# A change to a kernel

A Trainium2 kernel in raw Bass. Each change is traced through the code before it is run; then its result is given, and at the end why.

## The inputs

From the reference program:

~~~python
D_MODEL = 1024
BATCH = 1
SEQ = 256
DEPTH = 2
DEC_BATCH = 8
DEC_SEQ = 1
PAST_LEN = 1024
PAGE_SIZE = 128
N_ATTN_LAYERS = (DEPTH + 1) // 2
N_SSM_LAYERS = DEPTH // 2
RMS_EPS = 1e-6
MLA_HEADS = 16
QK_NOPE = 64
QK_ROPE = 32
V_DIM = 64
Q_RANK = 384
KV_RANK = 256
MLA_IN = Q_RANK + KV_RANK + QK_ROPE
ROPE_THETA = 10000.0
ATTN_SCALE = (QK_NOPE + QK_ROPE) ** -0.5
Q_BLOCK = 128
D_INNER = 2 * D_MODEL
SSM_HEAD_DIM = 64
SSM_HEADS = D_INNER // SSM_HEAD_DIM
SSM_GROUPS = 4
D_STATE = 128
CONV_W = 4
CONV_DIM = D_INNER + 2 * SSM_GROUPS * D_STATE
SSM_IN = D_INNER + CONV_DIM + SSM_HEADS
SSD_CHUNK = 128
DT_MIN = 0.001
DT_MAX = 0.1
D_FF = 2816
N_EXPERTS = 8
TOP_K = 2
D_FF_EXPERT = 2816
kernel_name = 'hybrid_mla_mamba2_moe_adaln_step'
F32 = jnp.float32
~~~

## The kernel

This version passes the check below. Parts that the changes do not touch are left out, as marked.

~~~python
from contextlib import ExitStack
import concourse.bass as bass
from concourse import mybir
F32 = mybir.dt.float32
I32 = mybir.dt.int32
ALU = mybir.AluOpType
ACT = mybir.ActivationFunctionType
AX = mybir.AxisListType.X
ds = bass.ds
P = 128
D = 1024
DC = D // P
TP = 256
NB = 8
T = TP + NB
TOKS = [(0, 128), (128, 128), (256, NB)]
EPS = 1e-6
H = 16
NOPE, ROPE, VD = 64, 32, 64
QK = NOPE + ROPE
QR, KVR = 384, 256
QC, KC = QR // P, KVR // P
SCALE = QK ** -0.5
PAST, PAGE = 1024, 128
NPG = PAST // PAGE
DI = 2048
IC = DI // P
SH, SP_, SG, SN = 32, 64, 4, 128
HG = SH // SG
# ... lines 30 to 33 left out
NE = 8
CAPH, CAPL = 128, 64
CAPS = CAPH + CAPL
ROUNDS = -(-T // CAPH)
NP = NE // 2
# ... lines 39 to 49 left out
    order = []
# ... lines 51 to 64 left out
    before = len(range(t % MS, MOE, NS)) if t % MS < NS else 0
# ... lines 66 to 68 left out
C_ID, C_ONE, C_U, C_UX, C_CAUSAL, C_IOTA = 0, 128, 256, 384, 512, 640
# ... lines 70 to 73 left out
C_SEL = C_TIE + NE
C_TOK = C_SEL + 9
C_ALL = C_TOK + 3
V_BADA, V_GMIX, V_GFFN = 0, 96, 112
# ... lines 78 to 83 stand in the diff
    return 16 * (n // NS + 1)
def ada1_pairs(h):
    return range(h * 12 // H, (h + 1) * 12 // H)
def build(nc, a, o):
    ctx = ExitStack()
    def sb(name, shape, dt=F32, c=None):
        return (c or ctx).enter_context(nc.sbuf_tensor(name, shape, dt))
    def sem(name):
        return ctx.enter_context(nc.semaphore(name))
    bank = [ctx.enter_context(nc.psum_tensor(f"bank{i}", [P, 512], F32)) for i in range(8)]
# ... lines 94 to 101 left out
    small = sb("small", [P, DC, NB])
    eps = sb("eps", [P, 2])
    ring = sb("ring", [P, NS, SLOT])
    ident = cst[:, C_ID:C_ID + P]
    ones = cst[:, C_ONE:C_ONE + P]
# ... lines 107 to 115 left out
    wkvb = sb("wkvb", [P, KC, 2 * D], c=c1)
    latcache = sb("latcache", [P, 4, NPG, KVR + ROPE], c=c1)
    wqb = latcache[:, 0:2, :, :].rearrange("p a b c -> p (a b c)")[:, 0:QC * H * QK].rearrange(
# ... lines 119 to 151 left out
    pages = sb("pages", [1, NB * NPG], I32, c=c1)
# ... lines 153 to 155 left out
    c2 = ExitStack()
    actT = sb("actT", [P, FC, T], c=c2)
# ... lines 158 to 163 stand in the diff
    convbuf = sb("convbuf", [P, 4 * (3 + T) + 2 * TP], c=c3)
    raw = convbuf[:, 0:4 * (3 + T)].rearrange("p (u t) -> p u t", u=4)
    acc = convbuf[:, 4 * (3 + T):].rearrange("p (u t) -> p u t", u=2)
    coff = convbuf[:, 0:8 * P].rearrange("p (u q t) -> p u q t", u=2, q=4)
    ecum = convbuf[:, 8 * P:12 * P].rearrange("p (q t) -> p q t", q=4)
    stT = sb("stT", [P, CVC, NB, 3], c=c3)
    usbuf = sb("usbuf", [P, CVC, 3 + 3 * NB], c=c3)
    usv = usbuf[:, :, :].rearrange("p c t -> p (c t)")
    tail = usv[:, 0:CVC * (3 + NB)].rearrange("p (c t) -> p c t", c=CVC)
    usy = usv[:, CVC * (3 + NB):CVC * (3 + 2 * NB)].rearrange("p (c t) -> p c t", c=CVC)
    ust = usv[:, CVC * (3 + 2 * NB):].rearrange("p (c t) -> p c t", c=CVC)
    btok = usv[:, 0:2 * P].rearrange("p (t n) -> p t n", t=2)
    cbT = usv[:, 2 * P:4 * P].rearrange("p (t n) -> p t n", t=2)
    dtbuf = sb("dtbuf", [P, 3, T], c=c3)
    dtw, dta, dtb = (dtbuf[:, i, :] for i in range(3))
    hin = dtbuf[:, :, :].rearrange("p i t -> p (i t)")[:, 0:512]
    dtT = sb("dtT", [P, T], c=c3)
# ... lines 181 to 187 stand in the diff
    segs = sb("segs", [P, 32 * P], c=c3)
# ... lines 189 to 195 stand in the diff
    st = sb("st", [P, 2, IC, SN], c=c3)
    wide = sb("wide", [P, 4 * T], c=c3)
    uout = wide[:, 0:8 * SN].rearrange("p (c n) -> p c n", c=8)
# ... lines 199 to 209 stand in the diff
    comb = sb("comb", [P, 3, NE], c=c4)
    slotix = sb("slotix", [P, 3, NE], c=c4)
    r1 = sb("r1", [P, 3], c=c4)
    r2 = sb("r2", [P, 3], c=c4)
    cnt = sb("cnt", [P, NE], c=c4)
# ... lines 215 to 238 left out
    yeH = sb("yeH", [P, D], c=c4)
    yeL = sb("yeL", [P, D], c=c4)
    ringx = sb("ringx", [P, MS - NS, SLOT], c=c4)
    hrow = nc.dram_tensor("hrow", [T, D], F32, kind="Internal").ap()
    hgrow = sb("hgrow", [P, 2, D], c=c4)
    rowix = [sb(f"rowix{i}", [P, 1], I32, c=c4) for i in range(2)]
# ... lines 245 to 258 stand in the diff
      heads_copied heads_turned lora_products lora_scalar lora_vector osamp_copied router_done start_in
      start_turned weights_ready zeroed""".split()
    s = {name: sem(name) for name in names}
    ring_ready = [sem(f"ring_ready{i}") for i in range(NS)]
# ... lines 263 to 269 stand in the diff
    wg0 = a["ffn_w_gate"][0].rearrange("(c p) n -> p c n", p=P)
    wu0 = a["ffn_w_up"][0].rearrange("(c p) n -> p c n", p=P)
# ... lines 272 to 299 left out
    def _(sp):
        def fill(slot, dst, src):
            sp.dma_start(dst, src).then_inc(ring_ready[slot], 16)
        def fill8(n, dst_cols, src, extra=0):
            sp.wait_ge(s["units"], extra * 2 + unit(n - NS))
            fill(n % NS, slot8(n)[:, 0:src.shape[1], 0:dst_cols], src)
        def ada(layer, base, first, last):
            for j in range(2 * (last - first)):
                n = base + j
                if n >= NS:
                    sp.wait_ge(s["units"], unit(n - NS))
                col = 512 * (first + j // 2)
                fill(n % NS, slot4(n), wada[layer, :, 4 * (j % 2):4 * (j % 2) + 4, col:col + 512])
        sp.dma_start(cn[0:1, :], a["c_prompt"]).then_inc(s["start_in"], 16)
        sp.dma_start(cn[1:9, :], a["c_sample"]).then_inc(s["start_in"], 16)
        sp.dma_start(cst[:], a["consts"]).then_inc(s["start_in"], 16)
        sp.dma_start(vn[0:96, 0, :], a["b_ada"].rearrange("l (r p) -> (l r) p", p=P)).then_inc(s["vecs_in"], 16)
        sp.dma_start(vn[96:112, 0, :], a["norm_mix_g"].rearrange("l (r p) -> (l r) p", p=P)).then_inc(s["vecs_in"], 16)
        sp.dma_start(vn[112:128, 0, :], a["norm_ffn_g"].rearrange("l (r p) -> (l r) p", p=P)).then_inc(s["vecs_in"], 16)
        sp.dma_start(vn[0:96, 1, :], a["ssm_conv_w"][0].rearrange("k (r p) -> (k r) p", p=P)).then_inc(s["vecs_in"], 16)
        sp.dma_start(vn[96:120, 1, :], a["ssm_conv_b"][0].rearrange("(r p) -> r p", p=P)).then_inc(s["vecs_in"], 16)
        sp.dma_start(vn[120:128, 1, :], a["norm_final_g"].rearrange("(r p) -> r p", p=P)).then_inc(s["vecs_in"], 16)
        sp.dma_start(vn[0:3, 2, :], a["mla_q_norm_g"][0].rearrange("(r p) -> r p", p=P)).then_inc(s["vecs_in"], 16)
        sp.dma_start(vn[3:5, 2, :], a["mla_kv_norm_g"][0].rearrange("(r p) -> r p", p=P)).then_inc(s["vecs_in"], 16)
        sp.dma_start(vn[5:21, 2, :], a["ssm_norm_g"][0].rearrange("(r p) -> r p", p=P)).then_inc(s["vecs_in"], 16)
        sp.dma_start(xn[:, 0:2, :], a["x_prompt"][0].rearrange("(c p) d -> p c d", p=P)).then_inc(s["x_in"], 16)
        sp.dma_start(xn[0:NB, 2, :], a["x_sample"].rearrange("b s d -> (b s) d")).then_inc(s["x_in"], 16)
        ada(0, ADA0, 0, 4)
        for j, w in enumerate((256, 256, 160)):
            fill8(IN0 + j, w, win0[:, :, 256 * j:256 * j + w])
        ada(0, ADAR, 4, 12)
# ... lines 331 to 337 stand in the diff
            load_pages(sp, b, lat_of(b), rope_of(b))
        sp.wait_ge(s["olat_group"], 2)
        with sp.Fori(0, 2) as i:
            for j in range(4):
                for w, src in enumerate((wg0, wu0)):
                    fill8(GU + 2 * j + w, 256, src[:, :, ds(i * 1024 + 256 * j, 256)], i * NS)
        for j in range(8, 11):
            for w, src in enumerate((wg0, wu0)):
# ... lines 346 to 355 left out
        for j in range(8):
            n = WOUT + j
            sp.wait_ge(s["units"], unit(n - NS))
            fill(n % NS, ring[:, n % NS, :].rearrange("p (c n) -> p c n", c=IC), wout_d[:, :, P * j:P * (j + 1)])
        sp.wait_ge(s["router_done"], 4)
        rounds = sp.value_load(rnd[0:1, 0:1], min_val=1, max_val=ROUNDS)
        with sp.Fori(0, rounds) as r:
            for p in range(NP):
                expert = {"heavy": sp.value_load(ids[0:1, p:p + 1], min_val=0, max_val=NE - 1),
                          "light": sp.value_load(ids[0:1, NP + p:NP + p + 1], min_val=0, max_val=NE - 1)}
                for tile in MOE_TILES[p * (MT // NP):(p + 1) * (MT // NP)]:
                    _, who, kind, g, i = tile
# ... lines 368 to 372 left out
                    else:
                        rows = SLOT // width
                        src = (mg if kind == "gate" else mu)[ds(e, 1), :, rows * i:rows * (i + 1), f0:f0 + width]
                    sp.wait_ge(s["moe_used"], r * MT + (t + 1))
                    sp.dma_start(moe_slot(t).rearrange("p (c n) -> p c n", c=rows),
                                 src.rearrange("a p c n -> (a p) c n")).then_inc(moe_ready[t % MS], 16)
    @block.gpsimd
# ... lines 380 to 395 stand in the diff
                g.wait_ge(s["ada_turned"], 24)
            if b == 0:
# ... lines 398 to 406 left out
                g.dma_start(o[5][0].rearrange("b s r -> (b s) r"), ltok[0:NB, 2, KVR:]).then_inc(s["out_done"], 16)
        g.wait_ge(s["out_done"], 64)
# ... lines 409 to 416 stand in the diff
            g.dma_start(st[:, b], sview[b]).then_inc(st_loaded[b], 16)
        g.dma_start(o[9][0][:, 0:2, :], a["state_conv"][0][:, 1:3, :]).then_inc(s["out_done"], 16)
# ... lines 419 to 437 stand in the diff
        g.wait_ge(s["rows_out"], 48)
        g.wait_ge(s["router_done"], 4)
# ... lines 440 to 449 left out
        for t in range(2):
            g.wait_ge(s["yout_scalar"], t + 1)
            g.wait_ge(s["rows_copied"], DC + 6 + t + 1)
            g.dma_start(o[0][0, t * P:(t + 1) * P, :], yout[:, t, :]).then_inc(s["out_done"], 16)
        g.wait_ge(s["yout_scalar"], 3)
        g.wait_ge(s["rows_copied"], DC + 9)
# ... lines 456 to 458 left out
    def _(pe):
        mm = pe.matmul
        def tile_ready(n, more=0):
            pe.wait_ge(ring_ready[n % NS], more + ready_value(n))
        def square_sum(k, c):
            pe.wait_ge(s["sq_ready"], k * DC + c + 1)
            mm(bank[SQUARES[k]][:, 0:T], ones, squares(k, c), start=c == 0, stop=c == DC - 1).then_inc(s["ss_ready"], 1)
# ... lines 466 to 492 left out
        def ada_turn(u, out, copied):
            pe.wait_ge(s["ada_copied"], copied)
            for q in range(4):
                m = mm(out[q], adaS[:, u, q * P:(q + 1) * P], cst[:, C_SEL:C_SEL + 9], start=True, stop=True)
            m.then_inc(s["ada_turned"], 1)
        for c in range(DC):
            square_sum(0, c)
        pe.wait_ge(s["cond_silu"], 1)
# ... lines 501 to 524 left out
        for b_, c_, n_ in ((6, QC, KC), (5, 0, QC)):
            for k in range(n_):
# ... lines 527 to 533 stand in the diff
            for k in range(KC):
# ... lines 535 to 538 left out
        for t, (t0, tn) in enumerate(TOKS):
# ... lines 540 to 634 left out
        for g_ in range(2):
# ... lines 636 to 762 left out
        for c in (DC - 2, DC - 1):
# ... lines 764 to 770 stand in the diff
                m = pe.transpose(bank[4 + n][:, 24 * c:24 * c + 24], stn[:, cc * P:(cc + 1) * P], ident[0:24, 0:24])
# ... lines 772 to 774 left out
        for k in range(DC):
            m = mm(bank[6][0:SH, 0:T], slot8(DTW)[:, k, 0:SH], hT[:, k, :], start=k == 0, stop=k == DC - 1)
# ... lines 777 to 798 left out
        pe.wait_ge(s["us_silu"], 1)
        for n in range(2):
            if n == 0:
                pe.wait_ge(s["tail_copied"], 6)
            for q in range(4):
                m = pe.transpose(bank[4 + n][0:NB, q * P:(q + 1) * P], bcT[:, 4 * n + q, TP:T], ident)
            m.then_inc(s["heads_turned"], 1)
        pe.wait_ge(s["weights_ready"], 2)
        W17 = 2 * NB + 1
        for h in range(SH):
            m = mm(bank[7][(h % 2) * 64:(h % 2) * 64 + 64, W17 * (h // 2):W17 * (h // 2 + 1)], ident[0:SH, h:h + 1].to_broadcast([SH, 64]),
                   exr[0:SH, :], start=True, stop=True)
        m.then_inc(s["heads_turned"], 1)
# ... lines 812 to 826 stand in the diff
                if t == 0 and g_ > 0:
                    pe.wait_ge(s["y_ready"], 2 * g_)
                for q in range(4):
# ... lines 830 to 836 stand in the diff
            for t in range(2):
                m = mm(bank[7][:, (2 + t) * P:(3 + t) * P], bcT[:, g_, t * P:(t + 1) * P], bcT[:, SG + g_, t * P:(t + 1) * P], start=True, stop=True)
# ... lines 839 to 853 left out
            mm(bank[7][:, :], btok[:, 0, :], xdt[:, 2, :], start=True, stop=True).then_inc(s["hin_done"], 1)
            pe.wait_ge(s["hin_copied"], g_ + 1)
# ... lines 856 to 859 left out
            m.then_inc(s["hlast_done"], 1)
            for half in range(2):
                pe.wait_ge(s["seg_ready"], 4 * g_ + 2 * half + 2)
                pe.wait_ge(s["coff_ready"], 2 * g_ + half + 1)
                b_ = bank[4 + half]
                for q in range(4):
# ... lines 866 to 869 left out
                    mm(b_[rows, c0_:c0_ + P], xdt[:, 0, x0], gseg[:, half, 0, q, :], start=True, stop=True, skip_group_check=True)
# ... lines 871 to 889 stand in the diff
                m = mm(bank[4 + t][0:tn, 0:NE], hT[:, k, t0:t0 + tn], wr[:, k, :], start=k == 0, stop=k == DC - 1)
# ... lines 891 to 893 left out
        for n in range(6):
            t, half = n // 2, n % 2
            tn = TOKS[t][1]
            if n >= 4:
                pe.wait_ge(s["rows_copied"], DC + n - 3)
# ... lines 899 to 901 left out
            m.then_inc(s["rows_turned"], 1)
# ... lines 903 to 913 left out
        pe.wait_ge(s["rows_copied"], DC + 6)
# ... lines 915 to 1043 left out
        for n in range(6):
# ... lines 1045 to 1052 left out
            m.then_inc(s["rows_turned"], 1)
    @block.scalar
    def _(act):
        f = act.activation
        def square(k, c):
            if k == 1 and c >= QC + KC:
                act.wait_ge(s["ss_ready"], k * DC + c - (QC + KC) + 1)
            f(squares(k, c), xT[:, c, :], ACT.Square).then_inc(s["sq_ready"], 1)
        def deviation(k):
            act.wait_ge(s["ss_ready"], (k + 1) * DC)
            f(rvar[:], bank[SQUARES[k]][:, 0:T], ACT.Sqrt, scale=1.0 / D, bias=eps[:, 0:1]).then_inc(s["std_ready"], 1)
        def shift_in(k, layer, shift):
            for c in range(DC):
                act.wait_ge(s["h_scaled"], k * (DC + 1) + c + 2)
                f(hT[:, c, 0:TP], hT[:, c, 0:TP], ACT.Identity, bias=mod[:, layer, shift * DC + c, 0:1]).then_inc(s["h_ready"], 1)
# ... lines 1068 to 1073 stand in the diff
                    act.wait_ge(s["rows_copied"], c + 1)
                square(k, c)
# ... lines 1076 to 1079 left out
        f(scT[:, :, 0:9], bank[4][:, 0:9 * DC].rearrange("p (c n) -> p c n", c=DC), ACT.Silu).then_inc(s["cond_silu"], 1)
        norm_act(0, 0, 0)
        for m in range(6):
            act.wait_ge(s["units"], unit(IN0 + m // 2, m % 2))
            if m < 5:
                f(projT[:, m, :], bank[m % 4][:, 0:T], ACT.Copy).then_inc(s["in0_copied"], 1)
            else:
                f(krT[64:96, 0, :], bank[m % 4][64:96, 0:T], ACT.Copy).then_inc(s["in0_copied"], 1)
        act.wait_ge(s["in0_copied"], 6)
        f(hT[:, 0:5, :], projT[:], ACT.Square).then_inc(s["lora_scalar"], 1)
        for i, (b_, width) in enumerate(((6, KVR), (5, QR))):
            act.wait_ge(s["lora_products"], 2 + i)
            f(hT[:, b_, :], bank[b_][:, 0:T], ACT.Sqrt, scale=1.0 / width, bias=eps[:, 0:1]).then_inc(s["lora_scalar"], 1)
        for n in range(4):
            act.wait_ge(s["v_done"], n + 1)
            f(vtok[:, n // 2, 512 * (n % 2):512 * (n % 2 + 1)], bank[n][:], ACT.Copy).then_inc(s["v_copied"], 1)
        for h in range(H):
            act.wait_ge(s["q_done"], h + 1)
            f(qT[0:QK, h, :], bank[h % 2][0:QK, 0:T], ACT.Copy).then_inc(s["q_copied"], 1)
            act.wait_ge(s["k_done"], h + 1)
            f(kT[0:NOPE, h, :], bank[2][64 * (h % 2):64 * (h % 2) + NOPE, 0:TP], ACT.Copy).then_inc(s["k_copied"], 1)
# ... lines 1101 to 1103 left out
            f(wkT[:, h % 2, :], bank[6][0:NOPE, 0:KVR], ACT.Copy).then_inc(s["wk_copied"], 1)
# ... lines 1105 to 1120 left out
        for g_ in range(2):
            for j in range(4):
# ... lines 1123 to 1128 left out
                for n in range(4):
                    c, half, i = n // 2, n % 2, 4 * b + n
                    act.wait_ge(s["lat_turned"], i + 1)
                    f(latT[:, b % 2, c, 512 * half:512 * (half + 1)], bank[4 + i % 2][:], ACT.Copy).then_inc(s["lat_copied"], 1)
# ... lines 1133 to 1137 left out
            f(sampP[:, PAST:PAST + NB], s8[:], ACT.Exp, bias=nm1[:], scale=SCALE, accum_out=ssum3[:, 2:3]).then_inc(s["samp_exp"], 1)
# ... lines 1139 to 1153 left out
        for c in range(CVC):
# ... lines 1155 to 1159 left out
            f(raw[:, c % 4, 3:3 + T], bank[c % 4][:, 0:T], ACT.Copy).then_inc(s["conv_copied"], 1)
# ... lines 1161 to 1163 left out
        def z_act(n0, n1):
            for n in range(n0, n1):
# ... lines 1166 to 1172 stand in the diff
        f(dtT[0:SH, :], dta[0:SH, :], ACT.Ln).then_inc(s["dt_scalar"], 1)
        z_act(0, 2)
        act.wait_ge(s["weights_ready"], 1)
        f(feat[0:SH, 2:5, :], feat[0:SH, 2:5, :], ACT.Exp).then_inc(s["feat_exp"], 1)
        z_act(2, 4)
        act.wait_ge(s["us_ready"], 1)
        f(xcT[:, :, TP:T], usy[:, 0:IC, :], ACT.Silu)
        f(bcT[:, :, TP:T], usy[:, IC:CVC, :], ACT.Silu).then_inc(s["us_silu"], 1)
        act.wait_ge(s["heads_copied"], 3)
        f(expd[:, :, NB:2 * NB], expd[:, :, NB:2 * NB], ACT.Exp).then_inc(s["us_silu"], 1)
        for g_ in range(SG):
            for n in range(4 * g_, 4 * g_ + 4):
# ... lines 1185 to 1188 left out
                if n % 2:
                    if n > 1:
                        act.wait_ge(s["coff_ready"], n // 2)
                    f(ecum, bank[6][:].rearrange("p (q t) -> p q t", q=4), ACT.Exp).then_inc(s["ecum_exp"], 1)
            act.wait_ge(s["hin_done"], g_ + 1)
            f(hin, bank[7][:], ACT.Copy).then_inc(s["hin_copied"], 1)
            act.wait_ge(s["hlast_done"], g_ + 1)
            if g_:
                act.wait_ge(s["hlast_out"], 16 * g_)
            f(hout, bank[7][:].rearrange("p (q n) -> p q n", q=4), ACT.Copy).then_inc(s["hlast_copied"], 1)
            act.wait_ge(s["hlast_copied"], g_ + 1)
            act.dma_start(o[6][0, 0, HG * g_:HG * (g_ + 1)].rearrange("(q j) p n -> (j p) q n", j=2), hout).then_inc(s["hlast_out"], 16)
            z_act(*Z_BEHIND[g_])
            act.wait_ge(s["zy_ready"], g_ + 1)
# ... lines 1203 to 1213 stand in the diff
        f(eps[:, 1:2], eps[:, 0:1], ACT.Exp)
        act.wait_ge(s["router_done"], 1)
        f(prob[:], rt[0][:], ACT.Exp).then_inc(s["rt_exp"], 1)
        for n in range(6):
            t, half = n // 2, n % 2
            tn = TOKS[t][1]
            act.wait_ge(s["rows_turned"], DC + n + 1)
            f(htok[0:tn, t, 512 * half:512 * (half + 1)], bank[n % 4][0:tn, :], ACT.Copy).then_inc(s["rows_copied"], 1)
        act.wait_ge(s["router_done"], 4)
        rounds = act.value_load(rnd[0:1, 0:1], min_val=1, max_val=ROUNDS)
        def gathered(n):
            for i in range(4):
                act.wait_ge(s["gathered"], n * 4 + (i + 1))
                f(hg[:, 2 * i:2 * i + 2, :], bank[i % 2][:, 0:2 * CAPS].rearrange("p (j t) -> p j t", j=2), ACT.Copy).then_inc(s["hg_ready"], 1)
        with act.Fori(0, rounds) as r:
            for p in range(NP):
# ... lines 1230 to 1232 left out
                for g, (_, width) in enumerate(GROUPS):
# ... lines 1234 to 1240 left out
                    f(turnH[:, 0:width // P, :], bank[3][:, 0:width].rearrange("p (q t) -> p q t", t=P), ACT.Copy).then_inc(s["moe_copied"], 1)
                act.wait_ge(s["moe_used"], r * MT + moe_done(p, "heavy", "down", NG - 1))
                for half in range(2):
                    f(yeH[:, 512 * half:512 * (half + 1)], bank[4 + half][:], ACT.Copy).then_inc(s["ye_ready"], 1)
                act.wait_ge(s["moe_used"], r * MT + moe_done(p, "light", "down", NG - 1))
                for half in range(2):
                    f(yeL[:, 512 * half:512 * (half + 1)], bank[6 + half][:], ACT.Copy).then_inc(s["ye_ready"], 1)
# ... lines 1248 to 1257 left out
    def _(v):
        steps = [0]
        def link(ins):
            steps[0] += 1
            ins.then_inc(s["dve_step"], 1)
            v.wait_ge(s["dve_step"], steps[0])
# ... lines 1264 to 1298 left out
        v.tensor_copy(vec[:], bank[5][:, 0:V_ALL]).then_inc(s["ada_copied"], 2)
        for c in range(DC):
            v.wait_ge(s["rows_turned"], c + 1)
            v.tensor_copy(xT[:, c, :], bank[c % 4][:, 0:T]).then_inc(s["rows_copied"], 1)
# ... lines 1303 to 1308 left out
            v.tensor_copy(adaS[:, q % 2, :], bank[4 + q % 2][:]).then_inc(s["ada_copied"], 1)
# ... lines 1310 to 1312 left out
        for i, (b_, c0_, c1_) in enumerate(((6, QC, QC + KC), (5, 0, QC))):
            v.wait_ge(s["lora_scalar"], 2 + i)
            link(v.reciprocal(hT[:, b_, :], hT[:, b_, :]))
            for c in range(c0_, c1_):
                ins = v.scalar_tensor_tensor(out=projT[:, c, :], in0=projT[:, c, :], scalar=vec[:, V_QG + c:V_QG + c + 1],
# ... lines 1318 to 1339 left out
                v.tensor_copy(adaS[:, (h // 2) % 2, :], bank[3][:]).then_inc(s["ada_copied"], 1)
# ... lines 1341 to 1365 left out
                v.tensor_copy(adaS[:, p % 2, :], bank[3 + 4 * (p % 2)][:]).then_inc(s["ada_copied"], 1)
# ... lines 1367 to 1374 left out
        for g_ in range(2):
# ... lines 1376 to 1393 left out
            for n in range(3):
                v.wait_ge(s["samp_pt_turned"], 3 * g_ + n + 1)
                if n < 2:
                    ins = v.tensor_copy(sampPT[:, 4 * n:4 * n + 4, :], bank[4 + n][:].rearrange("p (q t) -> p q t", q=4))
                else:
                    ins = v.tensor_copy(sampPT[0:NB, NPG, :], bank[6][0:NB, 0:P])
# ... lines 1400 to 1410 left out
        with v.Fori(0, FC // 2) as j:
            for q in range(2):
                v.wait_ge(s["gate_silu"], j * 2 + (q + 1))
                v.wait_ge(s["units"], j * 4 + unit(GU + 1, q))
                v.tensor_tensor(actT[:, ds(j * 2 + q, 1), :], sgate[:, q:q + 1, :], bank[2 + q][:, 0:T].unsqueeze(1), ALU.mult).then_inc(s["act_ready"], 1)
# ... lines 1416 to 1433 left out
            v.scalar_tensor_tensor(out=a_, in0=r_[:, 3:3 + TP], scalar=w[3], in1=a_, op0=ALU.mult, op1=ALU.add).then_inc(s["conv_summed"], 1)
        v.wait_ge(s["conv_summed"], CVC)
# ... lines 1436 to 1442 stand in the diff
        v.wait_ge(s["dt_scalar"], 1)
        v.tensor_scalar(A, B_, 1.0, None, ALU.add).then_inc(s["dt_vector"], 1)
# ... lines 1445 to 1461 left out
        v.tensor_scalar(feat[0:SH, 3, :], feat[0:SH, 2, :], e1, None, ALU.add).then_inc(s["weights_ready"], 1)
        v.tensor_copy(exr[0:SH, 0:NB], L[:, TP:T])
        v.tensor_copy(exr[0:SH, NB:2 * NB], X[:, TP:T])
        v.tensor_copy(exr[0:SH, 2 * NB:], hp_[0:SH, 2:3]).then_inc(s["weights_ready"], 1)
# ... lines 1466 to 1468 left out
        v.tensor_tensor(feat[0:SH, 4, :], feat[0:SH, 4, :], feat[0:SH, 1, :], ALU.mult).then_inc(s["weights_ready"], 1)
# ... lines 1470 to 1476 left out
            v.wait_ge(s["tail_turned"], n + 1)
            v.tensor_copy(cvtok[0:3 + NB, 512 * n:512 * (n + 1)], bank[4 + n % 2][0:3 + NB, :]).then_inc(s["tail_copied"], 1)
# ... lines 1479 to 1513 stand in the diff
            if hv == 0:
# ... lines 1515 to 1520 stand in the diff
            for t in range(2):
                v.wait_ge(s["xt_turned"], 2 * g_ + t + 1)
                src = bank[4 + t][:].rearrange("p (h x) -> p h x", h=HG)
                for slot, kind in (((0, 0), (2, 2), (3, 3)) if t == 0 else ((1, 1), (4, 4))):
                    ins = v.tensor_tensor(xdt[:, slot, :].rearrange("p (h x) -> p h x", h=HG), src,
                                          bc(wtok[:, kind, HG * g_:HG * (g_ + 1)], [P, HG, SP_]), ALU.mult)
            ins.then_inc(s["xdt_ready"], 1)
# ... lines 1528 to 1531 left out
            def seg(n):
# ... lines 1533 to 1536 left out
                for q in range(4):
                    hh = HG * g_ + 4 * half + q
                    ins = v.tensor_scalar(dseg[:, n % 2, q, :], bank[6][:, q * P:(q + 1) * P], wtok[:, 5 + t, hh:hh + 1], 0.0,
                                          ALU.subtract, ALU.min)
                ins.then_inc(s["seg_min"], 1)
            def weigh(n):
# ... lines 1543 to 1545 left out
                if t:
                    v.wait_ge(s["ecum_exp"], n // 2 + 1)
                    v.tensor_tensor(coff[:, half], ecum, mid(bcT[:, SG + g_, P:TP], 4), ALU.mult).then_inc(s["coff_ready"], 1)
# ... lines 1549 to 1564 stand in the diff
                    c = 4 * g_ + 2 * half + q
                    ins = v.scalar_tensor_tensor(out=xcT[:, c, 0:TP], in0=xcT[:, c, 0:TP], scalar=expd[:, c, 2 * NB:2 * NB + 1],
                                                 in1=bank[4 + half][:, q * TP:(q + 1) * TP], op0=ALU.mult, op1=ALU.add)
# ... lines 1568 to 1594 stand in the diff
        v.memset(sgL[:], 0.0).then_inc(s["moe_act"], 1)
# ... lines 1596 to 1600 left out
        for t, (_, tn) in enumerate(TOKS):
            ins = v.tensor_copy(rt[1][0:tn, t, :], bank[4 + t][0:tn, 0:NE])
# ... lines 1603 to 1617 left out
        link(v.scalar_tensor_tensor(out=rt[2][:], in0=rt[1][:], scalar=-2.0, in1=prob[:], op0=ALU.mult, op1=ALU.add))
# ... lines 1619 to 1629 left out
        link(v.scalar_tensor_tensor(out=keys[:], in0=bank[7][:, 3 * NE:4 * NE], scalar=float(NE), in1=cst[:, C_TIE:C_TIE + NE],
                                    op0=ALU.mult, op1=ALU.add))
# ... lines 1632 to 1646 left out
        for rows, t0, t1 in ((P, 0, 2), (NB, 2, 3)):
            ins = v.tensor_scalar(slotix[0:rows, t0:t1, :], slotix[0:rows, t0:t1, :], -1.0, None, ALU.add)
# ... lines 1649 to 1654 left out
        def picks(p):
            for t, (t0, tn) in enumerate(TOKS):
                v.tensor_scalar(pick[0:tn, t, 0:CAPH], iota[0:tn], slots[0:tn, t, p:p + 1], None, ALU.is_equal)
                ins = v.tensor_scalar(pick[0:tn, t, CAPH:CAPS], iota[0:tn, 0:CAPL], slots[0:tn, t, NP + p:NP + p + 1], None, ALU.is_equal)
            ins.then_inc(s["pick_ready"], 1)
        def weighted(p):
            for t, (t0, tn) in enumerate(TOKS):
                v.tensor_scalar(pickw[0:tn, t, 0:P], iota[0:tn], slots[0:tn, t, p:p + 1], combs[0:tn, t, p:p + 1], ALU.is_equal, ALU.mult)
                ins = v.tensor_scalar(pickw[0:tn, t, P:2 * P], iota2[0:tn], slots[0:tn, t, NP + p:NP + p + 1],
# ... lines 1664 to 1715 left out
            v.tensor_copy(yout[0:tn, t, 512:1024], bank[(3 + t) % 4][0:tn, :]).then_inc(s["rows_copied"], 1)
# ... lines 1717 to 1761 left out
~~~

## The check

Each version is built for the chip and then run in the instruction-level simulator with its race detector on. The run must end, and the outputs must be finite and agree with the reference within bounds. A version can fail by a data race, a semaphore race, a deadlock, NaN or inf, wrong values, a read of memory that it has not written, or a refusal by the build. The simulator fills memory that was never written with NaN and refuses most reads of bytes that still belong to an earlier tile.

## Change 1, to the kernel above

~~~diff
--- before.py
+++ after.py
@@ -78,6 +78,7 @@
 V_CW, V_CB, V_GFIN = 128, 224, 248
 V_QG, V_KVG, V_SNG = 256, 259, 261
 V_ALL = 277
+RENEW = [NB - 2, NB - 1] + list(range(NB - 2))
 def unit(n, q=1):
     return 2 * n + q + 1
 def ready_value(n):
@@ -158,6 +159,7 @@
     sgate = sb("sgate", [P, 2, T], c=c2)
     c2.close()
     c3 = ExitStack()
+    wr = sb("wr", [P, DC, NE], c=c3)
     xcT = sb("xcT", [P, IC, T], c=c3)
     bcT = sb("bcT", [P, 2 * SG, T], c=c3)
     sz = sb("sz", [P, IC, T], c=c3)
@@ -181,7 +183,8 @@
     dtA = sb("dtA", [P, T], c=c3)
     hp_ = sb("hp_", [P, 4], c=c3)
     feat = sb("feat", [P, 7, P], c=c3)
-    wtok = sb("wtok", [P, 7, SH], c=c3)
+    wtok = sb("wtok", [P, 8, SH], c=c3)
+    bcdot = wtok[:, 7, :].rearrange("p (g b) -> p g b", g=SG)
     exr = sb("exr", [P, 2 * NB + 1], c=c3)
     expd = sb("expd", [P, IC, 2 * NB + 1], c=c3)
     xdt = sb("xdt", [P, 5, 512], c=c3)
@@ -189,7 +192,6 @@
     dseg = segs[:, 0:8 * P].rearrange("p (u q t) -> p u q t", u=2, q=4)
     eseg = segs[:, 8 * P:16 * P].rearrange("p (u q t) -> p u q t", u=2, q=4)
     gseg = segs[:, 16 * P:32 * P].rearrange("p (u v q t) -> p u v q t", u=2, v=2, q=4)
-    outn = segs[:, 0:2 * T].rearrange("p (u t) -> p u t", u=2)
     cvtok = segs[0:3 + NB, 0:CVC * P]
     hout = stT[:, :, :, :].rearrange("p c b k -> p (c b k)")[:, 0:4 * P].rearrange("p (q n) -> p q n", q=4)
     bctok = sb("bctok", [NB, D], c=c3)
@@ -199,11 +201,17 @@
     ysT = sb("ysT", [P, IC, NB], c=c3)
     xds = sb("xds", [P, IC, NB], c=c3)
     stn = sz[:, :, :].rearrange("p c t -> p (c t)")[0:3 * NB, 0:CVC * P]
-    sqi = wide[:, :].rearrange("p (c t) -> p c t", c=4)
+    sqi = [z.rearrange("p (c t) -> p c t", c=4) for z in (wide[:, :], segs[:, 16 * P:16 * P + 4 * T])]
+    outn = segs[:, 16 * P + 4 * T:16 * P + 6 * T].rearrange("p (u t) -> p u t", u=2)
+    xbc = usv[:, 4 * P:5 * P].rearrange("p (c b) -> p c b", c=IC)
+    xflat = xcT[:, :, :].rearrange("p c t -> p (c t)")
+    renewed = [z.rearrange("p (c n) -> p c n", c=IC) for z in (xflat[:, 0:IC * SN], xflat[:, IC * SN:2 * IC * SN], segs[:, 0:IC * SN])]
+    brow = [xdt[:, i, :] for i in range(5)] + [convbuf[:, 512 * i:512 * (i + 1)] for i in range(3)]
+    bcd = nc.dram_tensor("bcd", [NB, D], F32, kind="Internal").ap()
     c3.close()
     c4 = ExitStack()
+    sb("wr_kept", [P, DC, NE], c=c4)
     htok = sb("htok", [P, 3, D], c=c4)
-    wr = sb("wr", [P, DC, NE], c=c4)
     prob = sb("prob", [P, 3, NE], c=c4)
     rt = [sb(f"rt{i}", [P, 3, NE], c=c4) for i in range(4)]
     msk = sb("msk", [P, 3, NE], c=c4)
@@ -245,14 +253,14 @@
     index_log = nc.dram_tensor("index_log", [ROUNDS * NP, 1], I32, kind="Internal").ap()
     yout = sb("yout", [P, 3, D], c=c4)
     c4.close()
-    names = """vecs_in x_in wmla_in pages_in ssm_in wr_in cond_silu rows_turned rows_copied ada_added ada_copied ada_turned x_ready
+    names = """vecs_in x_in pool_in cond_silu rows_turned rows_copied ada_added ada_copied ada_turned x_ready
       sq_ready ss_ready std_ready h_scaled h_ready x_final yout_scalar in0_copied ltok_turned ltok_copied v_done v_copied
       q_done q_copied k_done k_copied wk_turned wk_copied q_rotated q_ready qlat_done s_done s_maxed s_exp p_ready
       pt_turned pt_copied o_done o_copied lat_turned lat_copied rope_turned rope_copied samp_scored samp_maxed
       samp_exp samp_p_ready samp_pt_turned samp_pt_copied olat_group os_done wo_added gate_silu act_ready down_added
       stn_turned stn_copied conv_copied conv_summed conv_silu us_ready us_silu tail_turned tail_copied feat_exp
       xt_turned xdt_ready btok_copied cb_done cb_ready cum_spread seg_min seg_exp seg_ready ecum_exp
-      coff_ready hin_done hin_copied y_done y_ready hlast_done hlast_copied hlast_out bc_spread st_ready ys_ready
+      coff_ready hin_done hin_copied y_done y_ready hlast_done hlast_copied hlast_out c_spread rows_spread outer_ready st_ready ys_ready
       z_silu zy_ready gsq_ready gss_ready wout_added logit_done rt_exp rank_done pick_ready
       gathered index_done index_ready rows_out rows_gathered hg_ready back_turned back_ready ye_ready scat_done scat_added moe_used
       moe_silu moe_act moe_turned moe_copied out_done dve_step units dt_scalar dt_vector gated_vector gained
@@ -263,7 +271,7 @@
     moe_ready = ring_ready + [sem(f"moe_ready{i}") for i in range(NS, MS)]
     lat_ready = [sem(f"lat_ready{i}") for i in range(NB)]
     st_loaded = [sem(f"st_loaded{i}") for i in range(2)]
-    st_stored = [sem(f"st_stored{i}") for i in range(2)]
+    st_stored = [sem(f"st_stored{i}") for i in range(3)]
     wada = a["w_ada"].rearrange("l (c p) n -> l p c n", p=P)
     win0 = a["mla_w_in"][0].rearrange("(c p) n -> p c n", p=P)
     wo_d = a["mla_w_o"][0].rearrange("(c p) n -> p c n", p=P)
@@ -331,7 +339,7 @@
         ada(1, ADA1, 0, 12)
         for j in range(4):
             fill8(WO + j, 256, wo_d[:, :, 256 * j:256 * (j + 1)])
-        sp.wait_ge(s["pages_in"], 16)
+        sp.wait_ge(s["pool_in"], 16)
         sp.wait_ge(s["units"], unit(GU + 3 - NS))
         sp.wait_ge(s["ada_turned"], 24)
         for b in (4, 5):
@@ -380,16 +388,16 @@
     def _(g):
         g.memset(eps[:], EPS)
         g.memset(scT[:], 0.0).then_inc(s["zeroed"], 1)
-        g.dma_start(pages[:], a["page_table"].rearrange("b n -> (b n)").rearrange("(a n) -> a n", a=1)).then_inc(s["pages_in"], 16)
+        g.dma_start(pages[:], a["page_table"].rearrange("b n -> (b n)").rearrange("(a n) -> a n", a=1)).then_inc(s["pool_in"], 16)
         g.wait_ge(s["start_turned"], 1)
         g.wait_ge(s["start_turned"], 2)
         g.wait_ge(s["rows_turned"], DC)
         g.wait_ge(s["units"], unit(ADA0 + 7))
-        g.dma_start(wkvb[:], a["mla_w_kvb"][0].rearrange("(c p) n -> p c n", p=P)).then_inc(s["wmla_in"], 16)
-        g.dma_start(wqb, a["mla_w_qb"][0].rearrange("(c p) n -> p c n", p=P)).then_inc(s["wmla_in"], 16)
+        g.wait_ge(s["pool_in"], 16)
+        g.dma_start(wkvb[:], a["mla_w_kvb"][0].rearrange("(c p) n -> p c n", p=P)).then_inc(s["pool_in"], 16)
+        g.dma_start(wqb, a["mla_w_qb"][0].rearrange("(c p) n -> p c n", p=P)).then_inc(s["pool_in"], 16)
         g.memset(qpeT[0:ROPE, :, H:32], 0.0).then_inc(s["zeroed"], 1)
         g.memset(qlatT[:, :, :, H:32], 0.0).then_inc(s["zeroed"], 1)
-        g.wait_ge(s["pages_in"], 16)
         for b in (0, 1, 2, 3, 6, 7):
             if b == 6:
                 g.wait_ge(s["units"], unit(GU + 3 - NS))
@@ -409,8 +417,9 @@
         g.wait_ge(s["down_added"], DC)
         g.memset(raw[:, :, 0:3], 0.0).then_inc(s["zeroed"], 1)
         for i, name in enumerate(("ssm_dt_bias", "ssm_a_log", "ssm_d")):
-            g.dma_start(hp_[0:SH, i:i + 1], a[name][0].rearrange("(h a) -> h a", a=1)).then_inc(s["ssm_in"], 16)
-        g.dma_start(stn, a["state_conv"][0].rearrange("b k n -> (b k) n")).then_inc(s["ssm_in"], 16)
+            g.dma_start(hp_[0:SH, i:i + 1], a[name][0].rearrange("(h a) -> h a", a=1)).then_inc(s["pool_in"], 16)
+        g.dma_start(stn, a["state_conv"][0].rearrange("b k n -> (b k) n")).then_inc(s["pool_in"], 16)
+        g.dma_start(wr[:], a["moe_w_router"][0].rearrange("(c p) n -> p c n", p=P)).then_inc(s["pool_in"], 16)
         sview = a["state_ssm"][0].rearrange("b (c j) p n -> b (j p) c n", j=2)
         oview = o[8][0].rearrange("b (c j) p n -> b (j p) c n", j=2)
         for b in range(2):
@@ -419,19 +428,26 @@
         g.wait_ge(s["tail_copied"], 6)
         g.dma_start(o[7][0, 0], cvtok[0:3, :]).then_inc(s["out_done"], 16)
         g.dma_start(o[9][0][:, 2, :], cvtok[3:3 + NB, :]).then_inc(s["out_done"], 16)
-        for b in range(NB):
-            g.wait_ge(s["st_ready"], 2 * b + 2)
-            g.dma_start(oview[b], st[:, b % 2]).then_inc(st_stored[b % 2], 16)
-            if b + 2 < NB:
-                g.wait_ge(st_stored[b % 2], 16 * (b // 2 + 1))
-                g.wait_ge(s["ys_ready"], b + 1)
-                g.dma_start(st[:, b % 2], sview[b + 2]).then_inc(st_loaded[b % 2], 16)
-        g.wait_ge(st_stored[0], 64)
-        g.wait_ge(st_stored[1], 64)
+        g.wait_ge(s["heads_copied"], 2)
+        g.dma_start(bcd, bctok[:]).then_inc(s["rows_spread"], 16)
+        for b in range(2, NB):
+            g.wait_ge(s["ys_ready"], b - 1)
+            g.dma_start(st[:, b % 2], sview[b]).then_inc(st_loaded[b % 2], 16)
+        g.wait_ge(s["rows_spread"], 16)
+        g.wait_ge(s["y_done"], 2 * SG)
+        for i, b in enumerate(RENEW):
+            g.dma_start(brow[i], bcd[b:b + 1, 0:512].to_broadcast([P, 512])).then_inc(s["rows_spread"], 16)
+        for i, b in enumerate(RENEW):
+            g.wait_ge(s["st_ready"], i + 1)
+            g.dma_start(oview[b], renewed[(i + 2) % 3]).then_inc(st_stored[(i + 2) % 3], 16)
+            if i < NB - 2:
+                g.dma_start(st[:, i % 2], sview[i]).then_inc(st_loaded[i % 2], 16)
+        g.wait_ge(st_stored[0], 48)
+        g.wait_ge(st_stored[1], 32)
+        g.wait_ge(st_stored[2], 48)
         g.wait_ge(s["hlast_out"], 64)
         g.wait_ge(s["out_done"], 112)
         g.wait_ge(s["wout_added"], DC)
-        g.dma_start(wr[:], a["moe_w_router"][0].rearrange("(c p) n -> p c n", p=P)).then_inc(s["wr_in"], 16)
         for t, (t0, tn) in enumerate(TOKS):
             g.wait_ge(s["rows_copied"], DC + 2 * t + 2)
             g.dma_start(hrow[t0:t0 + tn, :], htok[0:tn, t, :]).then_inc(s["rows_out"], 16)
@@ -527,7 +543,7 @@
                 m = mm(bank[b_][:, 0:T], ones, hT[:, c_ + k, :], start=k == 0, stop=k == n_ - 1)
             m.then_inc(s["lora_products"], 1)
         pe.wait_ge(s["lora_vector"], 1)
-        pe.wait_ge(s["wmla_in"], 32)
+        pe.wait_ge(s["pool_in"], 48)
         wv = wkvb[:, :, :].rearrange("p c (h x) -> p c h x", h=H)
         for n in range(4):
             t, half = n // 2, n % 2
@@ -764,7 +780,7 @@
             square_sum(2, c)
         keep_clock(bank[6], 3)
         linear(XBC, CVC, DC, hT, "conv_copied", 0, 4, h_from=2 * DC)
-        pe.wait_ge(s["ssm_in"], 64)
+        pe.wait_ge(s["pool_in"], 128)
         for n in range(2):
             for c in range(12):
                 cc = 12 * n + c
@@ -812,15 +828,16 @@
         pe.wait_ge(s["weights_ready"], 3)
         for i in range(7):
             m = pe.transpose(bank[6][:, SH * i:SH * (i + 1)], feat[0:SH, i, :], ident[0:SH, 0:SH])
-        m.then_inc(s["heads_turned"], 1)
+        pe.wait_ge(s["weights_ready"], 4)
+        mm(bank[6][:, 7 * SH:8 * SH], ones, small[:, 0:SG, :].rearrange("p g b -> p (g b)"), start=True, stop=True).then_inc(s["heads_turned"], 1)
         pe.wait_ge(s["heads_copied"], 2)
         pe.wait_ge(s["heads_copied"], 4)
         def spread(b):
-            pe.wait_ge(s["ys_ready"], b) if b else pe.wait_ge(s["heads_copied"], 3)
-            for n in range(2):
-                m = mm(bank[2 + n][:, :], ident[0:NB, b:b + 1].to_broadcast([NB, P]), bctok[:, 512 * n:512 * (n + 1)], start=True, stop=True)
-            m.then_inc(s["bc_spread"], 1)
+            if b >= 2:
+                pe.wait_ge(s["ys_ready"], b - 1)
+            mm(bank[2 + b % 2][:, :], ident[0:NB, b:b + 1].to_broadcast([NB, P]), bctok[:, 512:1024], start=True, stop=True).then_inc(s["c_spread"], 1)
         spread(0)
+        spread(1)
         cumsp = 0
         for g_ in range(SG):
             for t in range(2):
@@ -830,7 +847,6 @@
                     m = pe.transpose(bank[4 + t][:, q * P:(q + 1) * P], xcT[:, 4 * g_ + q, t * P:(t + 1) * P], ident)
                 m.then_inc(s["xt_turned"], 1)
             if g_ > 0:
-                spread(2 * g_)
                 pe.wait_ge(s["hlast_copied"], g_)
             for t in range(2):
                 pe.transpose(bank[7][:, t * P:(t + 1) * P], bcT[:, g_, t * P:(t + 1) * P], ident)
@@ -871,19 +887,22 @@
                     mm(b_[rows, c0_ + P:c0_ + TP], xdt[:, 1, x0], gseg[:, half, 1, q, :], start=True, stop=False, skip_group_check=True)
                     m = mm(b_[rows, c0_ + P:c0_ + TP], hin[:, x0], coff[:, half, q, :], start=False, stop=True, skip_group_check=True)
                 m.then_inc(s["y_done"], 1)
-            spread(2 * g_ + 1)
+            if g_ < SG - 1:
+                spread(2 * g_ + 2)
             z_chunks(*Z_BEHIND[g_])
+            if g_ < SG - 1:
+                spread(2 * g_ + 3)
         pe.wait_ge(s["gated_vector"], 1)
         pe.wait_ge(s["gained"], SG)
         linear(WOUT, DC, IC, sz, "wout_added", 0, 2)
         for n in range(4):
             pe.wait_ge(s["gsq_ready"], n + 1)
             for k in range(4):
-                m = mm(bank[7][:, 0:T], ones, sqi[:, k, :], start=n == 0 and k == 0, stop=n == 3 and k == 3)
+                m = mm(bank[7][:, 0:T], ones, sqi[n % 2][:, k, :], start=n == 0 and k == 0, stop=n == 3 and k == 3)
             m.then_inc(s["gss_ready"], 1)
         linear(WOUT, DC, IC, sz, "wout_added", 2, norm=3, lag=2)
         keep_clock(bank[6], 3)
-        pe.wait_ge(s["wr_in"], 16)
+        pe.wait_ge(s["pool_in"], 128)
         for k in range(DC):
             pe.wait_ge(s["h_ready"], 3 * DC + k + 1)
             for t, (t0, tn) in enumerate(TOKS):
@@ -1068,6 +1087,8 @@
         def norm_act(k, layer, shift):
             f(eps[:, 1:2], eps[:, 0:1], ACT.Sqrt)
             for c in range(DC):
+                if k == 3 and c + 1 < NB:
+                    outer(c + 1)
                 if k:
                     act.wait_ge(s["x_ready"], (k - 1) * DC + c + 1)
                 else:
@@ -1166,7 +1187,7 @@
                 act.wait_ge(s["units"], unit(ZW + n // 2, n % 2))
                 f(sz[:, n, :], bank[n % 2][:, 0:T], ACT.Silu).then_inc(s["z_silu"], 1)
         act.wait_ge(s["dt_vector"], 1)
-        act.wait_ge(s["ssm_in"], 64)
+        act.wait_ge(s["pool_in"], 128)
         f(dtb[0:SH, :], dta[0:SH, :], ACT.Exp)
         f(hp_[0:SH, 3:4], hp_[0:SH, 1:2], ACT.Exp).then_inc(s["dt_scalar"], 1)
         act.wait_ge(s["dt_vector"], 2)
@@ -1203,11 +1224,24 @@
             for c in range(4 * g_, 4 * g_ + 4):
                 ins = f(sz[:, c, 0:TP], xcT[:, c, 0:TP], ACT.Copy, scale=vec[:, V_SNG + c:V_SNG + c + 1])
             ins.then_inc(s["gained"], 1)
+        def outer(i):
+            if i == 0:
+                act.wait_ge(s["rows_spread"], 16 + 16 * NB)
+            if i == 1:
+                act.wait_ge(s["gated_vector"], 1)
+            if i >= 3:
+                act.wait_ge(st_stored[(i + 2) % 3], 16 * (i // 3))
+            b = RENEW[i]
+            for c in range(IC):
+                ins = f(renewed[(i + 2) % 3][:, c, :], brow[i][:, SN * (c // 4):SN * (c // 4 + 1)], ACT.Copy, scale=xds[:, c, b:b + 1])
+            ins.then_inc(s["outer_ready"], 1)
+        act.wait_ge(s["zy_ready"], SG + 1)
         for n in range(4):
-            act.wait_ge(s["zy_ready"], SG + 1)
-            if n:
-                act.wait_ge(s["gss_ready"], n)
-            f(sqi, xcT[:, 4 * n:4 * n + 4, :], ACT.Square).then_inc(s["gsq_ready"], 1)
+            if n >= 2:
+                act.wait_ge(s["gss_ready"], n - 1)
+            f(sqi[n % 2], xcT[:, 4 * n:4 * n + 4, :], ACT.Square).then_inc(s["gsq_ready"], 1)
+            if n == 1:
+                outer(0)
         act.wait_ge(s["gss_ready"], 4)
         f(rvar[:], bank[7][:, 0:T], ACT.Sqrt, scale=1.0 / DI, bias=eps[:, 0:1]).then_inc(s["gsq_ready"], 1)
         norm_act(3, 1, 3)
@@ -1436,7 +1470,7 @@
         link(v.tensor_copy(small[:, 0, :], tail[:, 0, 3:]))
         W, A, B_, L, X = (z[0:SH, :] for z in (dtw, dta, dtb, dtT, dtA))
         v.wait_ge(s["units"], unit(DTW))
-        v.wait_ge(s["ssm_in"], 64)
+        v.wait_ge(s["pool_in"], 128)
         link(v.tensor_scalar(W, bank[6][0:SH, 0:T], hp_[0:SH, 0:1], None, ALU.add))
         link(v.tensor_scalar(A, W, -1.0, None, ALU.mult))
         v.tensor_tensor(A, A, W, ALU.min).then_inc(s["dt_vector"], 1)
@@ -1479,35 +1513,23 @@
         for n in range(2):
             v.wait_ge(s["heads_turned"], n + 1)
             v.tensor_copy(bctok[:, 512 * n:512 * (n + 1)], bank[4 + n][0:NB, :]).then_inc(s["heads_copied"], 1)
+        v.wait_ge(s["us_silu"], 1)
+        v.tensor_tensor(small[:, 0:SG, :], bcT[:, 0:SG, TP:T], bcT[:, SG:2 * SG, TP:T], ALU.mult).then_inc(s["weights_ready"], 1)
         v.wait_ge(s["heads_turned"], 3)
         v.tensor_copy(expd[:], bank[7][:, 0:IC * (2 * NB + 1)].rearrange("p (c n) -> p c n", c=IC)).then_inc(s["heads_copied"], 1)
         v.wait_ge(s["heads_turned"], 4)
-        v.tensor_copy(wtok[:], bank[6][:, 0:7 * SH].rearrange("p (i h) -> p i h", i=7)).then_inc(s["heads_copied"], 1)
+        v.tensor_copy(wtok[:], bank[6][:, 0:8 * SH].rearrange("p (i h) -> p i h", i=8)).then_inc(s["heads_copied"], 1)
         v.wait_ge(s["heads_copied"], 4)
-        v.wait_ge(s["us_silu"], 1)
         v.wait_ge(s["us_silu"], 2)
         link(v.tensor_tensor(xds[:], xcT[:, :, TP:T], expd[:, :, 0:NB], ALU.mult))
         v.wait_ge(s["conv_silu"], CVC)
         v.wait_ge(s["out_done"], 112)
-        def state_update(b, hv):
+        def state_output(b, hv):
             if hv == 0:
-                v.wait_ge(s["bc_spread"], b + 1)
+                v.wait_ge(s["c_spread"], b + 1)
                 v.wait_ge(st_loaded[b % 2], 16 * (b // 2 + 1))
-                if b:
-                    v.wait_ge(s["ys_ready"], b)
             shape = [P, 2, SG, SN]
-            b_row = bank[2][:].rearrange("p (g n) -> p g n", g=SG)[:, 2 * hv:2 * hv + 2, :].unsqueeze(2).to_broadcast(shape)
-            xb = xds[:, 8 * hv:8 * hv + 8, b].rearrange("p (g h) -> p g h", g=2).unsqueeze(3).to_broadcast(shape)
-            link(v.tensor_tensor(uout.rearrange("p (g h) n -> p g h n", g=2), b_row, xb, ALU.mult))
-            state = st[:, b % 2, 8 * hv:8 * hv + 8, :]
-            for c in range(8):
-                decay = expd[:, 8 * hv + c, NB + b:NB + b + 1]
-                ins = v.scalar_tensor_tensor(out=state[:, c, :], in0=state[:, c, :], scalar=decay, in1=uout[:, c, :], op0=ALU.mult, op1=ALU.add)
-            ins.then_inc(s["st_ready"], 1)
-        def state_output(b, hv):
-            v.wait_ge(s["st_ready"], 2 * b + hv + 1)
-            shape = [P, 2, SG, SN]
-            c_row = bank[3][:].rearrange("p (g n) -> p g n", g=SG)[:, 2 * hv:2 * hv + 2, :].unsqueeze(2).to_broadcast(shape)
+            c_row = bank[2 + b % 2][:].rearrange("p (g n) -> p g n", g=SG)[:, 2 * hv:2 * hv + 2, :].unsqueeze(2).to_broadcast(shape)
             state = st[:, b % 2, 8 * hv:8 * hv + 8, :].rearrange("p (g h) n -> p g h n", g=2)
             link(v.tensor_tensor(uout.rearrange("p (g h) n -> p g h n", g=2), state, c_row, ALU.mult))
             ins = v.tensor_reduce(ysT[:, 8 * hv:8 * hv + 8, b:b + 1], uout, AX, ALU.add)
@@ -1515,6 +1537,16 @@
                 link(ins)
             else:
                 ins.then_inc(s["ys_ready"], 1)
+                v.wait_ge(s["ys_ready"], b + 1)
+        def state_renew(i):
+            v.wait_ge(s["outer_ready"], i + 1)
+            if i >= 2:
+                v.wait_ge(st_loaded[i % 2], 16 * ((i + 6) // 2 + 1))
+            out = renewed[(i + 2) % 3]
+            for c in range(IC):
+                ins = v.scalar_tensor_tensor(out=out[:, c, :], in0=st[:, i % 2, c, :], scalar=expd[:, c, NB + RENEW[i]:NB + RENEW[i] + 1],
+                                             in1=out[:, c, :], op0=ALU.mult, op1=ALU.add)
+            ins.then_inc(s["st_ready"], 1)
         def group(g_):
             if g_:
                 v.wait_ge(s["y_done"], 2 * g_)
@@ -1549,16 +1581,15 @@
             n0 = 4 * g_
             seg(n0)
             seg(n0 + 1)
-            state_update(2 * g_, 0)
+            state_output(2 * g_, 0)
             weigh(n0)
             seg(n0 + 2)
-            state_output(2 * g_, 0)
             weigh(n0 + 1)
             seg(n0 + 3)
-            state_update(2 * g_, 1)
+            state_output(2 * g_, 1)
             weigh(n0 + 2)
             weigh(n0 + 3)
-            state_output(2 * g_, 1)
+            state_output(2 * g_ + 1, 0)
             for half in range(2):
                 v.wait_ge(s["y_done"], 2 * g_ + half + 1)
                 for q in range(2):
@@ -1568,27 +1599,35 @@
                 ins.then_inc(s["y_ready"], 1)
         for g_ in range(SG):
             group(g_)
-            for hv in range(2):
-                state_update(2 * g_ + 1, hv)
-                state_output(2 * g_ + 1, hv)
+            state_output(2 * g_ + 1, 1)
             v.wait_ge(s["y_ready"], 2 * g_ + 2)
             v.wait_ge(s["z_silu"], 4 * g_ + 4)
             v.tensor_tensor(xcT[:, 4 * g_:4 * g_ + 4, 0:TP], xcT[:, 4 * g_:4 * g_ + 4, 0:TP], sz[:, 4 * g_:4 * g_ + 4, 0:TP],
                             ALU.mult).then_inc(s["zy_ready"], 1)
         v.wait_ge(s["ys_ready"], NB)
+        v.tensor_tensor(xbc.rearrange("p (g q) b -> p g q b", g=SG), xds[:].rearrange("p (g q) b -> p g q b", g=SG),
+                        bcdot.unsqueeze(2).to_broadcast([P, SG, 4, NB]), ALU.mult)
+        link(v.tensor_tensor(ysT[:], ysT[:], expd[:, :, NB:2 * NB], ALU.mult))
         link(v.tensor_tensor(xcT[:, :, TP:T], xcT[:, :, TP:T], bc(expd[:, :, 2 * NB], [P, IC, NB]), ALU.mult))
+        link(v.tensor_tensor(ysT[:], ysT[:], xbc, ALU.add))
         link(v.tensor_tensor(xcT[:, :, TP:T], xcT[:, :, TP:T], ysT[:], ALU.add))
         v.tensor_tensor(xcT[:, :, TP:T], xcT[:, :, TP:T], sz[:, :, TP:T], ALU.mult).then_inc(s["zy_ready"], 1)
         v.wait_ge(s["zy_ready"], SG + 1)
         v.tensor_tensor(sz[:, :, TP:T], xcT[:, :, TP:T], bc(vec[:, V_SNG:V_SNG + IC], [P, IC, NB]), ALU.mult).then_inc(s["gated_vector"], 1)
+        state_renew(0)
         v.wait_ge(s["gss_ready"], 4)
         v.wait_ge(s["gsq_ready"], 5)
         link(v.reciprocal(rstd[:], rvar[:]))
         for c in range(DC):
+            if c + 1 < DC:
+                state_renew(c + 1)
             v.wait_ge(s["units"], unit(WOUT + c))
             link(v.tensor_tensor(outn[:, c % 2, :], bank[c % 4][:, 0:T], rstd[:], ALU.mult))
             residual(c, outn[:, c % 2, :], 1, 2, "wout_added")
         norm(3, 1, 3, 4, V_GFFN + DC)
+        v.wait_ge(st_stored[0], 48)
+        v.wait_ge(st_stored[1], 32)
+        v.wait_ge(st_stored[2], 48)
         v.memset(turnH[:, 0, 0:NB], 0.0).then_inc(s["scat_added"], 1)
         v.memset(turnH[:, 1, 0:NB], 0.0).then_inc(s["x_final"], DC)
         v.memset(sgH[:], 0.0).then_inc(s["moe_act"], 1)
~~~

### Trace

1. Hunks in order.
   - `RENEW` = [6, 7, 0, 1, 2, 3, 4, 5].
   - `wr` moves to the base of c3, and `wr_kept` holds that place in c4.
   - `wtok` gains row 7, viewed as `bcdot`.
   - `sqi` becomes two buffers and `outn` moves inside `segs`. New views are `xbc`, `xflat`, `renewed` and `brow`, with the DRAM tensor `bcd`.
   - `pool_in` replaces four semaphores. `c_spread`, `rows_spread` and `outer_ready` are added, `bc_spread` goes, and `st_stored` has three entries.
   - Pool reorders the state loads, spreads the B rows and stores from `renewed`.
   - PE adds a B·C product in bank 6 and spreads only C, into bank 2 + b%2.
   - Scalar gains `outer(i)`. Vector replaces `state_update` by `state_renew`, adds the decay and xbc terms, and waits for the stores before the MoE memsets.

2. `pool_in`: pages give 16, and Pool executes `g.wait_ge(s["pool_in"], 16)` before it issues the next two, so SP's wait for 16 is met by pages alone. `wkvb` and `wqb` reach 48, PE's value. The next five DMAs (three `hp_`, `stn`, `wr`) come after `down_added` DC, far past PE's wait for 48, and reach 48 + 80 = 128. Every later wait is 128, the full total. The Trainium skill ("DMA: Bandwidth & Descriptors") warns that an intermediate value with several DMAs in flight shows nothing; here each threshold is a full sum of what can be in flight.

3. `wr` lies at the c3 base, over `actT`. Its DMA follows `down_added` DC, which Vector gives after PE has read `actT`. `wr_kept` has the same shape and is first in c4, so `htok` starts after it. The c4 tensors after the old `wr` keep their offsets (256 bytes moved in front of `htok`). c3 grows by 256 + 128 bytes. The total cannot be formed, because lines 94 to 101 are left out.

4. View bounds, in floats. `segs` has 4096: `renewed[2]` is 0..2048, `sqi[1]` 2048..3104, `outn` 3104..3632. `xflat` has 4224 and is used to 4096. `usbuf` has 648, and `xbc` uses 512..640. `convbuf` has 1068 + 512 = 1580, and `brow` uses 1536. All fit and are disjoint where live together.

5. B·C product: Vector waits `us_silu` 1, multiplies B and C sample columns into `small[:, 0:SG, :]`, and brings `weights_ready` from 3 to 4. PE waits 4 and multiplies by `ones`: 32 columns at 224..256 of bank 6. The `heads_turned` increment moves to this matmul, so the count is still 4. Does PE's wait for 4 form a cycle? Vector needs `heads_turned` 1 and 2, issued earlier by PE, and `us_silu` 1, which PE has already awaited. No cycle. `start=True` clears bits, not the transposed data. The printed rows agree with `wtok`'s copy of 8*32 columns, laid out (g b) as `bcdot` reads it. A later overwrite of `small` by Vector follows its wait for `heads_turned` 4.

6. C spreads: b = 0 and 1 go to banks 2 and 3 after `heads_copied` 4. For b = 2, PE waits `ys_ready` 1, the end of `state_output(0, 1)`, the last read of bank 2. For b = 3 it waits 2. In group 1, `spread(4)` waits 3 and `spread(5)` waits 4. In group 2, b = 6 and 7 wait 5 and 6. Could PE and Vector block? `state_output(2g+1, 0)` needs `c_spread` 2g+2, which was given in group g-1. `spread(2g+3)` needs `ys_ready` 2g+2, which Vector reaches after `y_done` 2g+2, already issued by PE. It closes. WOUT reaches banks 2 and 3 only after `gated_vector` 1, past all C reads.

7. State loads. Initially b = 0, 1. Pool then loads b = 2..7 after `ys_ready` b-1, so b-2 has been read. Vector waits 16*(b//2+1): 32 for b = 2, 64 for 6 and 7. Final residents are 6 and 7, matching `RENEW[0:2]`. `uout` is protected by `link` after half 0 and the new `ys_ready` wait after half 1.

8. B rows: `bctok` goes to `bcd` after `heads_copied` 2, and Pool waits `rows_spread` 16 before reading `bcd`. The eight broadcasts add 128, and Scalar waits 16 + 128 = 144. They overwrite `xdt` and `convbuf` after `y_done` 8. PE's state and `hin` products precede that increment, and the skill says matmuls complete in order. `ecum` reads precede `coff_ready` 8, which PE awaited before the last y products. Repeating a DMA source is allowed by the same page.

9. Renewal trips.
   - i=0: Scalar fills `renewed[2]`, old `dseg`/`eseg`, after `zy_ready` 5. `cvtok` there was drained under `out_done` 112. Vector uses st[0] = state 6.
   - i=1: `renewed[0]` overwrites `xcT`. Scalar's four squares precede it, and `gated_vector` 1 closes Vector's last `xcT` reads. WOUT reads `sz`, another tensor.
   - i=2: waits `st_loaded[0]` 80, the fifth load, state 0 = `RENEW[2]`.
   - i=4: buffer 0 waits `st_stored[0]` 16, the store of i=1; load wait 96.
   - i=7: buffer 0 waits 32; load wait 16*7 = 112, slot 1's four loads plus those at i = 1, 3, 5.
   Stores total 48, 32, 48, matching the final waits. A store on one semaphore is issued only after its predecessor was awaited by `outer`, so no count mixes.

10. Order cycle among Scalar, Vector and Pool: at norm column c, Scalar runs `outer(c+1)` before waiting for x column c. Vector runs `state_renew(c+1)` before producing that column. Pool stores in the same i order and loads state i immediately after. For c=2, `outer(3)` needs only store 0. Earlier, `outer(0)` needs `y_done` and Pool's loads, neither waiting on the norm. The chain advances.

11. Squares: n=2 reuses `sqi[0]` after `gss_ready` 1, and n=3 reuses `sqi[1]` after 2. PE picks `sqi[n % 2]` after `gsq_ready` n+1. `sqi[1]` overlays `gseg`, whose last PE reads are covered by `y_done` through `zy_ready`. `wide` was last used as `uout`, before the same increment.

12. Algebra: C·(decay·S + x·B) = decay·(C·S) + x·(B·C). `ysT` is scaled by `expd[:, :, NB:2*NB]`, which is exponentiated under `us_silu` 2, and `xbc` adds `xds`·`bcdot` with group c//4. The stored state is `st`·decay + B·`xds`, and `brow` selects the same group. The unlinked `xbc` write is followed on Vector's queue by linked instructions before its read. A missing wait would be the skill's stale-read case under "VectorE: DVE Perf Modes"; intervening instructions and their waits remove it.

13. c4 reuse: Vector waits all three `st_stored` totals before the `turnH` memset. Scalar writes `htok` after `router_done` 1, hence after those waits. The last `hout` DMA is awaited by Pool alone, and c3 has shifted 256 bytes against c4. Whether `turnH`, `sgH` or `sgL` lie over `stT` depends on lines 215 to 238, which are left out. No printed line shows an overlap. `squares(3, c)` and `residual` are also left out.

14. Weighing: no printed count, address or value fails. The riskiest access is `outer(1)` overwriting `xcT`, closed by `act.wait_ge(s["gated_vector"], 1)`. Remaining doubt lies in the unseen c4 offsets. The forecast is a pass.

Verdict before the run: it passes the check (chance of passing: 86 in 100).

### Result

The version failed with a data race.

~~~text
RaceCondition: Single-core race (core 0)
WRITE(ringx) without proper synchronization with prior op READ(stT) that updates hlast_out to 64, but this WRITE only waited on hlast_out >= 48. Both are SDMA packets (numbered per (queue, engine) ring, over the whole run, in the order their producers registered them): prior is packets on HWDGE queue of Activation (qActDynamicHW) engines 0,1,2,3,4,5,6,7,8,9,10,11,12,13,14,15 (#3 on engine 0); current is packets on HWDGE queue of SP (qSPDynamicHW) engines 0,1,2,3,4,5,6,7,8,9,10,11,12,13,14,15 (#176 on engine 0): different DMA queues, and nothing but a waited semaphore orders packets across queu [cut]
Prior Instruction I-9484 : ACT DMACopy wait:S[hlast_copied]>=4 out=[dt.float32@out_6_set+196608:[[128, 128], [16384, 4], [1, 128]]] in=[dt.float32@stT_set:[[576, 128], [128, 4], [1, 128]]] queue=qActDynamicHW mode=Copy oob_is_err=True cce_op=AluOpType.bypass single_packet=False ant_dge_precooked=True  update:S[hlast_out]+=16
Current Instruction I-554 :  SP DMACopy wait:S[moe_used]>=R[SP_tmp_551] out=[dt.float32@ringx_set:[[8192, 128], [1024, 2], [1, 1024]], R64[SP_bcreg0_lo:SP_bcreg0_hi]] in=[dt.float32@in_moe_w_down_set:R[SP_tmp_508][[1024, 128], [131072, 2], [1, 1024]], R64[SP_bcreg0_lo:SP_bcreg0_hi]] queue=qSPDynamicHW mode=Copy oob_is_err=True cce_op=AluOpType.bypass single_packet=False ant_dge_precooked=True  update:S[moe_ready8]+=16
~~~

## Trying a fix

The message says that SP's MoE fill of `ringx` overwrites `stT`, where `hout` lies, without proper synchronization with Scalar's last `hout` store, which reads it. The four stores bring `hlast_out` to 64; the write inherits only 48, from Scalar's `16 * g_` wait at `g_` = 3. Before the change Pool waited for 64 and then issued the `wr` load, whose `wr_in` 16 PE awaited before the router. Moving that load before the state work cut this path: PE now waits `pool_in` 128, and Pool's wait does not reach SP before this fill. Step 13 saw that Pool alone waits, but looked only at the memset tensors. A repair must put 64 ahead of every c4 write. Vector's `st_stored` waits before the first c4 memset are the place; `out_done` 112 is already awaited by Vector.

~~~diff
--- before.py
+++ after.py
@@ -1629,4 +1629,5 @@
         v.wait_ge(st_stored[1], 32)
         v.wait_ge(st_stored[2], 48)
+        v.wait_ge(s["hlast_out"], 64)
         v.memset(turnH[:, 0, 0:NB], 0.0).then_inc(s["scat_added"], 1)
         v.memset(turnH[:, 1, 0:NB], 0.0).then_inc(s["x_final"], DC)
~~~

SP fills `ringx` only after `router_done` 4, which likely comes from Vector after these waits, so the last read of `stT` is ordered before it, and before Vector's memsets. No deadlock arises: Scalar issues the fourth store in group 3, long before the norm, and it needs nothing from Vector afterwards. 64 is the full count. The remaining risk is a second hidden race in c4 through a left-out line; the other orders that `wr_in` carried are awaited by Vector. Chance of passing: 90 in 100.

The patched version passed the check.

The run confirms that Vector's wait for `hlast_out` 64 clears the reported race and that the check finds no other; the patched version was not run on a chip. It cures the fault, keeps the whole change, and gives up any overlap of Vector's c4 memsets with the last store. "Every c4 write" is too wide: only writes over `stT`'s bytes need it. "The other orders that `wr_in` carried are awaited by Vector" is printed for `st_stored` and `out_done` only; how Vector stands to `wout_added` lies in left-out lines. `router_done` coming from Vector was a guess at left-out lines. A wait on SP before its MoE loop would order the reported write, but not a write by another engine over those bytes, if a left-out line has one.

## Why change 1 failed

The deciding rule is in the skill page "DMA: Bandwidth & Descriptors": for DMAs on different queues, the earlier one's full completion count, awaited, shows that it has finished, and the queues give no order between them. Before the change, Pool's wait reached SP through the late router-weight load and the router. On a chip nothing guarantees the order either, so the recurrent-state output could be corrupted. The long work between makes that unlikely in practice; not run.

The trace in hindsight. Step 13 closed with "No printed line shows an overlap". `ringx` is printed in c4, whose stack opens after `c3.close()` and reuses that space, and SP fills it. The step let an overlap that it could not see count as no overlap, instead of asking what proves the DMA complete before c4 is written.

Step 2 checked the `pool_in` arithmetic but never asked what the removed `wr_in` wait had carried. The printed Pool block shows five waits directly in front of the old `wr` DMA: `st_stored[0]` 64, `st_stored[1]` 64, `hlast_out` 64, `out_done` 112 and `wout_added` DC. Following `hlast_out` to SP would have exposed the lost order. The recounted semaphore values in steps 7 and 9 hold. Step 14's pass rested on the unsettled step 13.

To carry over. When a DMA is moved ahead of waits that stood before it, list every wait its completion used to carry to other engines, and for each order that a later access still needs, such as a write over reused SBUF bytes, see that something else carries it.
